# A change to a kernel

A Trainium2 kernel in raw Bass. Each change is traced through the code before it is run; then its result is given, and at the end why.

## The inputs

From the reference program:

~~~python
D_MODEL = 1024
BATCH = 1
SEQ = 128
DEPTH = 2
DEC_BATCH = 1
DEC_SEQ = 256
PAST_LEN = 128
GRID_W = 64
N_MIXERS = 2
EPS = 1e-6
N_MOD = 9
D_FF = 2816
FFN_RES = 0.5
D_RNN = 1280
RG_BLOCKS = 10
RG_BLOCK = D_RNN // RG_BLOCKS
CONV_W = 4
CONV_PAD_L = (CONV_W - 1) // 2
RG_C = 8.0
GLA_HEADS = 4
GLA_QK = D_MODEL // 2
GLA_V = D_MODEL
GLA_DK = GLA_QK // GLA_HEADS
GLA_DV = GLA_V // GLA_HEADS
GLA_RANK = 16
GLA_TAU = 16.0
GLA_CHUNK = 32
GLA_IN = 2 * GLA_QK + 2 * GLA_V + 2 * GLA_RANK
kernel_name = "hybrid_rglru_gla_diffusion_step"
~~~

The reference program's inputs, by name, type and shape:

~~~text
x_prompt: float32 [1, 128, 1024]
x_sample: float32 [1, 256, 1024]
c: float32 [1, 1024]
state_rglru: float32 [1, 1, 2, 1280]
state_gla: float32 [1, 1, 2, 4, 128, 256]
c_ctx: float32 [1024]
ada_w: float32 [2, 1024, 9216]
ada_b: float32 [2, 9216]
norm_g: float32 [2, 3, 1024]
ffn_w_in: float32 [2, 2, 1024, 5632]
ffn_w_out: float32 [2, 2, 2816, 1024]
rg_w_in: float32 [1, 1024, 2560]
rg_conv_w: float32 [1, 4, 1280]
rg_conv_b: float32 [1, 1280]
rg_w_a: float32 [1, 2, 10, 128, 128]
rg_b_a: float32 [1, 2, 1280]
rg_w_i: float32 [1, 2, 10, 128, 128]
rg_b_i: float32 [1, 2, 1280]
rg_lambda: float32 [1, 2, 1280]
rg_w_out: float32 [1, 1280, 1024]
gla_w_in: float32 [1, 1024, 3104]
gla_w_g2: float32 [1, 2, 16, 512]
gla_b_g: float32 [1, 2, 512]
gla_norm: float32 [1, 1024]
gla_w_out: float32 [1, 1024, 1024]
final_norm: float32 [1024]
~~~

## The kernel

This version passes the check below. Parts that the changes do not touch are left out, as marked.

~~~python
from contextlib import ExitStack
import numpy as np
import concourse.bass as bass
from concourse import mybir
F32 = mybir.dt.float32
F32R = mybir.dt.float32r
U8 = mybir.dt.uint8
ACT = mybir.ActivationFunctionType
ALU = mybir.AluOpType
P = 128
D = 1024
DC = D // P
# ... lines 13 to 18 stand in the diff
N_MOD = 9
DF = 2816
FC = DF // P
DR = 1280
RC = DR // P
# ... lines 24 to 29 left out
NT = T // P
# ... lines 31 to 38 left out
X_BANK = [0, 1, 2, 3, 0, 1, 0, 1, 0, 1]
X_AFTER_CONV = {4: 1, 5: 2, 6: 5, 7: 6, 8: 7, 9: 8}
B_BANK = [2, 3, 2, 3, 2, 3, 0, 2, 3, 1]
# ... lines 42 to 47 left out
RING = 4
KH = FC // 2
WMAX = KH * P
# ... lines 51 to 81 left out
def build(nc, d):
    ctx = ExitStack()
    def sb(name, shape, dt=F32, scope=None):
        return (scope or ctx).enter_context(nc.sbuf_tensor(name, shape, dt))
    def sem(name):
        return ctx.enter_context(nc.semaphore(name))
    with ctx:
        x = sb("x", [P, DC, T])
        raw = sb("raw", [P, RING, WMAX])
        w_hi_sb = sb("w_hi_sb", [P, RING, WMAX], F32R)
        w_lo_sb = sb("w_lo_sb", [P, RING, WMAX], F32R)
# ... lines 93 to 96 left out
        mod = mod_all[:, :, :].rearrange("p (l j) c -> p l j c", l=2)
        mod_turn = sb("mod_turn", [P, max(ADA_TURN), 2])
        gain = sb("gain", [P, 6, DC, 2])
# ... lines 100 to 107 stand in the diff
        scr = sb("scr", [P, 4, T])
        ss, sq, sq_last = (scr[:, j, :] for j in range(3))
        diag = scr[:, 3, :].rearrange("p (a b) -> p a b", a=NT)
        rstd = sb("rstd", [P, HEADS * NT])
        hbuf_scope = ExitStack()
        h_hi = sb("h_hi", [P, DC, T], F32R, hbuf_scope)
        h_lo = sb("h_lo", [P, DC, T], F32R, hbuf_scope)
        ffn_scope = ExitStack()
        a_hi = sb("a_hi", [P, FC, T], F32R, ffn_scope)
        a_lo = sb("a_lo", [P, FC, T], F32R, ffn_scope)
        ffn_scope.close()
        first_scope = ExitStack()
        ada_first = sb("ada_first", [P, ADA_START, DC * P], F32, first_scope)
# ... lines 121 to 138 stand in the diff
        sr = sb("sr", [P, DC, T], F32, gla_scope)
        bcum = sb("bcum", [P, HEADS, 2, T], F32, gla_scope)
# ... lines 141 to 146 left out
        gla_scope.close()
        og_scope = ExitStack()
        og_lo = sb("og_lo", [P, DC, T], F32R, og_scope)
        sb("og_gap", [P, 2 * DC, T], F32, og_scope)
# ... lines 151 to 167 stand in the diff
        bl = extra[:, at:at + 4 * HEADS].rearrange("p (h j) -> p h j", h=HEADS)
        ebl = extra[:, at + 4 * HEADS:at + 6 * HEADS].rearrange("p (h j) -> p h j", h=HEADS)
# ... lines 170 to 175 stand in the diff
        wz_lo = sb("wz_lo", [P, WZ], F32R, ctx)
        bank = [ctx.enter_context(nc.psum_tensor(f"bank{i}", [P, 512], F32)) for i in range(4)]
        wide = ctx.enter_context(nc.psum_tensor("wide", [P, 1024], F32))
        bank += [wide[:, 0:512], wide[:, 512:1024]]
        bank += [ctx.enter_context(nc.psum_tensor(f"bank{i}", [P, 512], F32)) for i in (6, 7)]
        sum_ps = bank[6][:, 0:NT]
# ... lines 182 to 190 left out
        conv_b = sm("conv_b")
        lam = sm("lam")
        h0 = sm("h0").rearrange("p (d m) -> p d m", d=2)
# ... lines 194 to 199 left out
        masks_loaded = sem("masks_loaded")
        masks_made = sem("masks_made")
# ... lines 202 to 214 left out
        w_used = sem("w_used")
# ... lines 216 to 224 left out
        consts = sem("consts")
# ... lines 226 to 241 left out
        hhi_ready = sem("hhi_ready")
        h_ready = sem("h_ready")
# ... lines 244 to 254 left out
        gate_read = sem("gate_read")
# ... lines 256 to 258 left out
        rg_u = sem("rg_u")
        rg_first = sem("rg_first")
# ... lines 261 to 266 stand in the diff
        rg_yready = sem("rg_yready")
        rgc_ready = sem("rgc_ready")
        gelu_ready = sem("gelu_ready")
# ... lines 270 to 323 left out
            return q // 3, q % 3
        def col_major(ap, q, n):
# ... lines 326 to 331 stand in the diff
            return ap
        ZZ_AT = [(0, 1, 2, 3), (4, 5), (6, 7), ()]
        zz_tmp = [tmp_a[:, 0, 0:T], tmp_a[:, 1, 0:T], ss[:, :], sq[:, :]]
# ... lines 335 to 360 left out
        def _(sp):
# ... lines 362 to 389 left out
            sp.dma_start(extra[:, :], d["c_row"].to_broadcast([P, 2 * D])).then_inc(crow_loaded, 16)
# ... lines 391 to 414 left out
            for m in range(DC):
                sp.wait_ge(h_ready, 8 * 6 + m + 1)
# ... lines 417 to 420 left out
        def _(pool):
            seq = Seq(pool, pool_seq)
# ... lines 423 to 431 stand in the diff
                        pool.wait_ge(ada_used, ADA_RING * i + (first + b - ADA_RING + 1))
                        pool.wait_ge(consts, 1)
# ... lines 434 to 439 left out
            def low_y(m):
# ... lines 441 to 446 stand in the diff
                n_ada += ADA_IN[f]
# ... lines 448 to 459 stand in the diff
                    n = hd * NLEV + l
# ... lines 461 to 471 left out
        def _(pe):
            def tile(out, slot, ks, hi, lo, start, stop, at=0):
                for j, k in enumerate(ks):
                    w = slice((at + j) * P, (at + j + 1) * P)
                    pe.matmul(out, w_hi_sb[:, slot, w], hi[k], start=start and j == 0, stop=False)
                    pe.matmul(out, w_hi_sb[:, slot, w], lo[k], start=False, stop=False)
                    last = pe.matmul(out, w_lo_sb[:, slot, w], hi[k], start=False,
# ... lines 479 to 484 stand in the diff
                for _ in range(n):
                    pe.matmul(out[:, 0:P], ones[:, :], ident, start=True, stop=True)
            def first_sums(q):
                pe.wait_ge(sq_added, (DC - 2) * (q + 1))
                for t in range(NT):
# ... lines 490 to 514 left out
            def spread_factor(q):
                pe.wait_ge(factor_ready, q + 1)
                for t in range(NT):
                    last = pe.matmul(rinv[:, t * P:(t + 1) * P], rstd[:, t:t + 1].to_broadcast([P, P]), ident,
                                     start=True, stop=True)
                last.then_inc(rinv_ready, 1)
            def norm(q):
                norm_sums(q)
                keep_busy(3)
# ... lines 524 to 530 stand in the diff
                    w = slice(k * P, (k + 1) * P)
                    pe.wait_ge(hi_ready, n0 + k + 1)
# ... lines 533 to 549 stand in the diff
                    pe.wait_ge(drained, base)
                    arriving(base, ks, chunks, hi_ready, ready, n0, early, bank, together)
                else:
                    first_tiles()
                with pe.Fori(1, n // RING) as i:
                    for b in range(RING):
                        pe.wait_ge(drained, RING * i + (base + b - RING + 1))
                        pe.wait_ge(w_split, RING * i + (base + b + 1))
                        tile(bank[b][:, 0:T], b, ks, *chunks, True, True).then_inc(w_used, 1)
# ... lines 559 to 570 left out
            def first_tiles():
                def part(k, tiles):
                    w = slice(k * P, (k + 1) * P)
                    pe.wait_ge(hhi_ready, k + 1)
# ... lines 575 to 579 left out
                    pe.wait_ge(h_ready, k + 1)
                    for b in tiles:
                        last = pe.matmul(bank[b][:, 0:T], w_hi_sb[:, b, w], h_chunks[1][k], start=False, stop=k == DC - 1)
                        if k == DC - 1:
                            last.then_inc(w_used, 1)
                three, fourth = range(RING - 1), RING - 1
                pe.wait_ge(consts, 1)
# ... lines 587 to 609 left out
                tile(bank[fourth][:, 0:T], fourth, range(3, DC), *h_chunks, False, True, 3).then_inc(w_used, 1)
            def ffn_out(f):
                base, n = BASE[f"ffn_out{f}"], COUNT[f"ffn_out{f}"]
                with pe.Fori(0, n // RING) as i:
                    for b in range(RING):
# ... lines 615 to 617 left out
                        if b == 1:
                            pe.wait_ge(a_ready, FC * (f + 1))
                        pe.wait_ge(w_split, RING * i + (base + b + 1))
                        tile(bank[t][:, 0:T], b, range(KH * half, KH * half + KH), *a_chunks,
                             half == 0, half == 1).then_inc(w_used, 1)
            def ffn(f, q):
                if q:
                    norm(q)
                one_tile_blocks(f"ffn_in{f}", h_chunks, range(DC), hhi_ready, h_ready, DC * q, DC - 1, RING - 1)
                pe.wait_ge(a_ready, FC * f + KH)
                ffn_out(f)
            ffn(0, 0)
# ... lines 630 to 636 stand in the diff
                pe.wait_ge(w_split, base + n + 1)
                if kind == "g":
                    for mm in gates_of(m):
                        pe.wait_ge(xc_ready, mm + 1)
                        at = 4 * (mm - m)
                        for t, out in enumerate((6, 7, 4, 5)):
                            if mm and t == 0:
# ... lines 644 to 650 stand in the diff
                            else:
                                last.then_inc(gate_done, 1)
                    continue
                if kind == "x":
                    out = X_BANK[m]
                    pe.wait_ge(conv_done, X_AFTER_CONV[m])
                else:
                    out = B_BANK[m]
                    if m in B_AFTER_CONV:
# ... lines 660 to 674 stand in the diff
            base = BASE["gla_qk"]
            pe.wait_ge(drained, base)
            arriving(base, range(DC), h_chunks, hhi_ready, h_ready, DC * 4, DC - 1, bank, RING - 1)
            for k in range(DC):
                w = slice(2 * RANK * k, 2 * RANK * k + P)
                pe.matmul(bank[4][:, 0:T], wz_hi[:, w], h_hi[:, k, :], start=k == 0, stop=False)
                pe.matmul(bank[4][:, 0:T], wz_hi[:, w], h_lo[:, k, :], start=False, stop=False)
                last = pe.matmul(bank[4][:, 0:T], wz_lo[:, w], h_hi[:, k, :], start=False, stop=k == DC - 1)
            last.then_inc(z_done, 1)
            for b in range(RING, DC):
                pe.wait_ge(drained, base + b - RING + 1)
                pe.wait_ge(w_split, base + b + 1)
                tile(bank[b % RING][:, 0:T], b % RING, range(DC), *h_chunks, True, True).then_inc(w_used, 1)
# ... lines 688 to 690 left out
                for u in ZZ_AT[b - RING]:
                    hd, dr = u // 2, u % 2
# ... lines 693 to 696 left out
            def value_part(b, t):
# ... lines 698 to 712 left out
                if t == NT - 1:
                    last.then_inc(w_used, 1)
            def r_part(b, half):
# ... lines 716 to 721 left out
                ks = range(DC // 2 * half, DC // 2 * half + DC // 2)
                last = tile(bank[b % 2][:, 0:T], b % RING, ks, *h_chunks, half == 0, half == 1, ks[0])
                if half:
                    last.then_inc(w_used, 1)
# ... lines 726 to 835 left out
            for k in range(DC):
# ... lines 837 to 845 left out
                for b in range(RING - 1):
                    last = pe.matmul(bank[GLA_OUT_BANK[b]][:, 0:T], w_hi_sb[:, b, w], og_chunks[1][k], start=False,
                                     stop=k == DC - 1)
                    if k == DC - 1:
                        last.then_inc(w_used, 1)
            pe.wait_ge(r_copied, DC)
            for b in range(RING - 1, DC):
# ... lines 853 to 855 left out
                tile(bank[GLA_OUT_BANK[b % RING]][:, 0:T], b % RING, range(DC), *og_chunks, True, True).then_inc(w_used, 1)
# ... lines 857 to 859 left out
        def _(act):
            A = nc.scalar.activation
            seq = Seq(act, act_seq)
            def hi_of(n, i=None, per=0):
# ... lines 864 to 866 left out
                if i is not None or n >= RING:
                    act.wait_ge(w_used, off * RING + (n - RING + 1))
                w = WIDTH[n]
                A(w_hi_sb[:, s, 0:w], raw[:, s, 0:w], ACT.Copy).then_inc(w_hi, 1)
# ... lines 871 to 873 left out
            def norm_stats(q):
                nc.scalar.preload_act_table_set("sqrt_and_others")
                act.wait_ge(x_sample, q)
                A(sq_last[:, TP:T], x[:, DC - 1, TP:T], ACT.Square).then_inc(sq_sample, 1)
                act.wait_ge(x_ready, DC * q)
                A(sq_last[:, 0:TP], x[:, DC - 1, 0:TP], ACT.Square).then_inc(sq_ready, 1)
                norm_std(q)
            def norm_std(q):
                act.wait_ge(sum_done, q + 1)
                A(rstd[:, 0:NT], sum_ps, ACT.Sqrt, bias=eps[:, :], scale=1.0 / D).then_inc(std_ready, 1)
            def first_mods(k):
# ... lines 885 to 889 left out
                A(mod_all[:, k, :], turned[:, k % 4, 32:34], ACT.Identity,
                  bias=ada_b[:, k:k + 1]).then_inc(first_mod, 1)
            def first_high(k):
# ... lines 893 to 897 left out
                last.then_inc(hhi_ready, 1)
            def high_h(q, m):
                layer, j = layer_of(q)
                if m:
                    act.wait_ge(y_ready, DC * q + m + 1)
                else:
# ... lines 904 to 910 stand in the diff
                act.wait_ge(small_loaded, 16)
# ... lines 912 to 920 left out
                act.wait_ge(consts, 2)
# ... lines 922 to 935 left out
            def norm_apply(q, tables):
                nc.scalar.preload_act_table_set(tables)
                if q == 1:
                    act.wait_ge(masks_made, 1)
# ... lines 940 to 946 left out
            def ffn_in(f):
                base = BASE[f"ffn_in{f}"]
                def turn(i, first=FC - 2):
                    off = 0 if i is None else i
                    for p in range(2):
                        pp = first + p if i is None else p
                        act.wait_ge(w_used, off * RING + (base + 2 * pp + 1))
                        A(tmp_b[:, p, 0:T], bank[2 * p][:, 0:T], ACT.Silu).then_inc(silu_ready, 1)
# ... lines 955 to 963 left out
                        act.wait_ge(consts, 1)
                        out = a_hi[:, pp, :] if i is None else \
                            a_hi[:, bass.ds(i * 2 + p, 1), :].rearrange("p a t -> p (a t)")
                        A(out, tmp_a[:, p, 0:T], ACT.Copy).then_inc(ahi_ready, 1)
# ... lines 968 to 980 left out
            def only_weights(name, q=None, per=1):
                for b in range(COUNT[name] - 1):
# ... lines 983 to 985 left out
                    if q == 1 and b == DC:
                        act.wait_ge(masks_loaded, 16)
                        A(masks[:, :, :], mask_in.rearrange("p (a b) -> p a b", a=NLEV), ACT.Copy).then_inc(masks_made, 1)
# ... lines 989 to 1003 left out
            def level_exp(n):
                hd, l = divmod(n, NLEV + 1)
                if l:
# ... lines 1007 to 1011 left out
                    A(e_slot[k % 4], e_slot[k % 4], ACT.Exp, scale=1.0 / TAU).then_inc(e_ready, 1)
# ... lines 1013 to 1030 left out
            def r_gate(b):
                act.wait_ge(w_used, BASE["gla_r"] + b + 1)
                A(sr[:, b, :], bank[b % 2][:, 0:T], ACT.Tanh, scale=0.5).then_inc(r_tanh, 1)
# ... lines 1034 to 1036 left out
            def og_std(n, a, b, ps):
                act.wait_ge(osum_done, n)
                A(rstd[:, a:b], ps, ACT.Sqrt, bias=eps[:, :], scale=1.0 / DV).then_inc(ostd, 1)
# ... lines 1040 to 1042 left out
            A(rgc[:, 5, :], lam, ACT.Abs).then_inc(act_seq, 1)
            seq.n += 1
            seq.wait()
            A(rgc[:, 6, :], rgc[:, 5, :], ACT.Exp, scale=-1.0).then_inc(rgc_ready, 1)
            act.wait_ge(rgc_ready, 2)
            A(rgc[:, 8, :], rgc[:, 7, :], ACT.Ln).then_inc(rgc_ready, 1)
# ... lines 1049 to 1051 left out
            act.wait_ge(rgc_ready, 4)
            def centre_tap(m):
# ... lines 1054 to 1060 stand in the diff
                if m == 3:
                    act.wait_ge(gate_done, GATES_BEFORE[1])
                elif m > 3:
                    act.wait_ge(w_used, base + block_of(m - 3) + 1)
                A(xc_hi[:, m % 3, :], xc[:, m % 4, :], ACT.Copy).then_inc(xchi_ready, 1)
            def gates(m):
                n = block_of(m)
                a, s = a_slot[m % 4], s_slot[m % 4]
# ... lines 1069 to 1097 stand in the diff
            centre_tap(0)
            ahead(base + 0)
# ... lines 1100 to 1198 left out
            act.wait_ge(rg_kept, RC)
            act.dma_start(d["rg_state"], rg_state[:, :, :]).then_inc(state_out, 16)
# ... lines 1201 to 1213 left out
            for b in range(RING, DC):
                n = BASE["gla_qk"] + b
                act.wait_ge(w_used, n + 1)
# ... lines 1217 to 1220 left out
                for u0 in ZZ_AT[b - RING][::2]:
                    made = seq.value()
                    for u in (u0, u0 + 1):
# ... lines 1224 to 1226 left out
                        seq.mark(A(zz_tmp[u % 4], bank[4 + u % 4][:, 0:T], ACT.Abs,
                                   bias=gla_b[:, u % 2, u // 2:u // 2 + 1]))
# ... lines 1229 to 1231 left out
                    for u in (u0, u0 + 1):
                        act.wait_ge(act_seq, made + 3 + u % 2)
                        A(zz_tmp[u % 4], zz_tmp[u % 4], ACT.Ln, bias=1.0).then_inc(sp_ready, 1)
                if b >= DC - 2:
                    level_exp(LEVELS_AT[0][b - DC + 3])
            for s in range(2 * DC):
# ... lines 1238 to 1261 left out
                if s == DC - 1:
                    act.wait_ge(w_used, BASE["gla_r"])
# ... lines 1264 to 1281 left out
        def _(dve):
# ... lines 1283 to 1294 left out
            def take_mods(j0, j1, n, src=None):
                dve.wait_ge(ada_used, n)
                bias = ada_b[:, j0:j1].rearrange("p (j a) -> p j a", a=1).to_broadcast([P, j1 - j0, 2])
# ... lines 1298 to 1315 left out
            def make_gain(q):
                layer, j = layer_of(q)
# ... lines 1318 to 1320 left out
            def make_halfgate(f):
                layer, j = f // 2, 2 * (f % 2)
                seq.step(V.tensor_scalar(halfgate[:, f, :, :], mod[:, layer, (3 * j + 2) * DC:(3 * j + 3) * DC, :],
                                         0.5, None, ALU.mult))
            def norm_stats(q):
                dve.wait_ge(std_ready, q + 1)
                V.reciprocal(rstd[:, 0:NT], rstd[:, 0:NT]).then_inc(factor_ready, 1)
# ... lines 1328 to 1339 left out
            def norm_apply(q):
                dve.wait_ge(rinv_ready, q + 1)
                if q == 6:
                    for m in range(DC):
                        V.scalar_tensor_tensor(y_out[:, m, :], x[:, m, :], final_g[:, m:m + 1], rinv,
                                               ALU.mult, ALU.mult).then_inc(h_ready, 1)
# ... lines 1346 to 1353 left out
            def scaled(q, m):
                if m > 1:
                    dve.wait_ge(h_ready, DC * q + m - 1)
                for t0, n, g in GROUPS if m else reversed(GROUPS):
                    last = V.scalar_tensor_tensor(tmp_a[:, m % 2, t0:t0 + n], x[:, m, t0:t0 + n],
                                                  gain[:, q, m, g:g + 1], rinv[:, t0:t0 + n], ALU.mult, ALU.mult)
                    if m == 0 and g:
                        last.then_inc(y_sample, 1)
                last.then_inc(y_ready, 1)
# ... lines 1363 to 1369 stand in the diff
                dve.wait_ge(hhi_ready, DC * q + m + 1)
                if m == 0:
# ... lines 1372 to 1380 stand in the diff
                dve.wait_ge(row_done, k + 1)
                if k >= 4:
                    dve.wait_ge(first_mod, k - 3)
                V.transpose(turned[:, k % 4, :], mod_bank[k % 3][:, 0:64]).then_inc(row_turned, 1)
            def without_spread(m):
                V.tensor_tensor(xr[:, 2 * m:2 * m + 2, :], x[:, 2 * m:2 * m + 2, :],
                                rinv.rearrange("p (a t) -> p a t", a=1).to_broadcast([P, 2, T]),
                                ALU.mult).then_inc(xr_ready, 2)
            def first_low(k):
                dve.wait_ge(first_mod, k + 1)
                dve.wait_ge(xr_ready, k + 1)
                if k > 1:
                    dve.wait_ge(h_ready, k - 1)
# ... lines 1394 to 1398 left out
                dve.wait_ge(hhi_ready, k + 1)
                V.tensor_tensor(h_lo[:, k, :], tmp_a[:, k % 2, :], h_hi[:, k, :].bitcast(F32),
                                ALU.subtract).then_inc(h_ready, 1)
            def first_phase():
                dve.wait_ge(small_loaded, 16)
                V.scalar_tensor_tensor(gain[:, 5, :, 0], ada_b[:, DC:2 * DC], 1.0, norm_g[:, 0, :],
                                       ALU.add, ALU.mult).then_inc(gain_base, 1)
# ... lines 1406 to 1408 left out
                V.tensor_tensor(tmp_a[:, :, :], tmp_a[:, :, :], first_sq[0], ALU.add).then_inc(sq_added, 3)
                dve.wait_ge(sq_made, 7)
                dve.wait_ge(sq_added, 3)
                V.tensor_tensor(tmp_a[:, :, :], tmp_a[:, :, :], first_sq[2], ALU.add).then_inc(sq_added, 3)
# ... lines 1413 to 1435 left out
            def ffn_in(f, ada=None):
# ... lines 1437 to 1449 left out
                def pair(i, p):
# ... lines 1451 to 1459 left out
                    dve.wait_ge(silu_ready, off * 4 + (FC * f + pp + 1))
                    dve.wait_ge(w_used, off * 2 * RING + (base + 2 * pp + 2))
                    dve.wait_ge(w_split, off * 2 * RING + min(base + 2 * pp + RING + 1, BLOCKS))
                    V.tensor_tensor(tmp_a[:, two, :], tmp_b[:, two, :], bank[2 * two + 1][:, 0:T],
                                    ALU.mult).then_inc(drained, 2)
# ... lines 1465 to 1470 left out
                    dve.wait_ge(ahi_ready, off * 4 + (FC * f + pp + 1))
                    at = slice(pp, pp + 1) if i is None else bass.ds(i * 4 + p, 1)
                    lo, hi = (b[:, at, :].rearrange("p a t -> p (a t)") for b in (a_lo, a_hi))
                    V.tensor_tensor(lo, tmp_a[:, two, :], hi.bitcast(F32), ALU.subtract).then_inc(a_ready, 1)
# ... lines 1475 to 1487 left out
            def add_square(q, m):
                dve.wait_ge(sq_made, (DC - 1) * q + m + 1)
                if m > 1:
                    dve.wait_ge(sq_added, (DC - 2) * q + m - 1)
# ... lines 1492 to 1499 stand in the diff
                last.then_inc(x_ready, 1)
            def ffn_out(f, ada=None):
                base = BASE[f"ffn_out{f}"]
                for b in range(2 * DC):
# ... lines 1504 to 1508 left out
                    if b % 2:
                        m = b // 2
                        dve.wait_ge(w_used, base + b + 1)
# ... lines 1512 to 1519 left out
            def mixer_out(name, layer, q, norm_q, banks):
                base = BASE[name]
                for b in range(DC):
                    dve.wait_ge(w_used, base + b + 1)
# ... lines 1524 to 1531 left out
            def rg_constants():
                dve.wait_ge(rgc_ready, 1)
                V.tensor_scalar(rgc[:, 7, :], rgc[:, 6, :], 1.0, None, ALU.add).then_inc(rgc_ready, 1)
# ... lines 1535 to 1546 left out
                V.tensor_scalar(rgc[:, 0:2, :], sm("gate_b").rearrange("p (a b) -> p a b", a=2), 0.5, None,
                                ALU.mult).then_inc(rgc_ready, 1)
# ... lines 1549 to 1559 left out
            n_ada += ADA_OUT
            base = BASE["rg"]
# ... lines 1562 to 1576 stand in the diff
                    else:
                        last.then_inc(conv_done, 1)
            def low_xc(m):
                dve.wait_ge(xchi_ready, m + 1)
                V.tensor_tensor(xc_lo[:, m % 3, :], xc[:, m % 4, :], xc_hi[:, m % 3, :].bitcast(F32),
                                ALU.subtract).then_inc(xc_ready, 1)
            def gated(m):
# ... lines 1584 to 1591 stand in the diff
                dve.wait_ge(rg_root, m + 1)
                V.scalar_tensor_tensor(s, a_slot[m % 4], 1.0, s, ALU.add, ALU.mult).then_inc(rg_q, 1)
            def driven(m):
                u = u_slot[m % 3]
                dve.wait_ge(rg_q, m + 1)
                dve.wait_ge(rg_p, m + 1)
                V.tensor_tensor(u, u, s_slot[m % 4], ALU.mult).then_inc(rg_u, 1)
# ... lines 1599 to 1610 stand in the diff
                for dr in range(2):
                    t = slice(None, None, -1) if dr else slice(None)
                    V.tensor_tensor_scan(s[:, dr, t], a[:, dr, t], u[:, dr, t], h0[:, 1, m:m + 1] if dr else 0.0,
                                         ALU.mult, ALU.add).then_inc(rg_scanned, 1)
            def both_ways(m):
# ... lines 1616 to 1623 stand in the diff
                V.tensor_tensor(y32[:, m, :], a_slot[m % 4][:, 0, :], gate[:, m, :], ALU.mult).then_inc(rg_yc, 1)
            taps(0)
# ... lines 1626 to 1765 left out
            dve.wait_ge(consts, 4)
            def take_qk(b):
                dve.wait_ge(w_used, BASE["gla_qk"] + b + 1)
                V.tensor_scalar(qk[:, b // 2, b % 2, :], bank[b % RING][:, 0:T], 1.0 if b % 2 else QSCALE, None,
                                ALU.mult).then_inc(drained, 1)
# ... lines 1771 to 1773 left out
            for b in range(RING, DC):
                ahead(BASE["gla_qk"] + b)
                for u0 in ZZ_AT[b - RING][::2]:
# ... lines 1777 to 1779 left out
                    for dr in range(2):
                        dve.wait_ge(sp_ready, u0 + dr + 1)
                        V.tensor_scalar(tmp_b[:, dr, 0:T], bank[4 + (u0 + dr) % 4][:, 0:T], gla_b[:, dr, hd:hd + 1],
                                        0.0, ALU.add, ALU.min).then_inc(zz_drained, 1)
                    made = seq.value()
                    for dr in range(2):
                        dve.wait_ge(zz_drained, u0 + dr + 1)
                        lg = tmp_b[:, dr, 0:T]
                        seq.mark(V.tensor_tensor(lg, lg, zz_tmp[(u0 + dr) % 4], ALU.subtract))
                    for dr in range(2):
                        dve.wait_ge(dve_seq, made + dr + 1)
                        back = slice(None, None, -1) if dr else slice(None)
                        V.tensor_tensor_scan(bcum[:, hd, dr, back], reset[:, :], tmp_b[:, dr, 0:T][:, back],
                                             0.0, ALU.mult, ALU.add).then_inc(b_ready, 1)
# ... lines 1794 to 1798 left out
            def merge(n):
# ... lines 1800 to 1802 left out
                ps = bank[4 + n % 2][:, 0:T]
# ... lines 1804 to 1958 left out
    for dr in range(2):
# ... lines 1960 to 1989 left out
~~~

## The check

Each version is built for the chip and then run in the instruction-level simulator with its race detector on. The run must end, and the outputs must be finite and agree with the reference within bounds. A version can fail by a data race, a semaphore race, a deadlock, NaN or inf, wrong values, a read of memory that it has not written, or a refusal by the build. The simulator fills memory that was never written with NaN and refuses most reads of bytes that still belong to an earlier tile.

## Change 1, to the kernel above

~~~diff
--- before.py
+++ after.py
@@ -13,6 +13,8 @@
 TP, TS = 128, 256
 T = TP + TS
 GROUPS = [(0, TP, 0), (TP, TS, 1)]
+GAP = 2
+TG = T + GAP
 GRID_W = 64
 ROWS = TS // GRID_W
 EPS = 1e-6
@@ -100,8 +102,11 @@
         halfgate = sb("halfgate", [P, 4, DC, 2])
         ones = sb("ones", [P, P])
         eps = sb("eps", [P, 1])
-        rgc = sb("rgc", [P, 12, 2 * RC])
+        sb("rgc_gap", [P, 2 * DC])
         rg_state = sb("rg_state", [P, 2, RC])
+        slot_scope = ExitStack()
+        rg_slots = sb("rg_slots", [P, 4, 2, TG], F32, slot_scope)
+        slot_scope.close()
         tmp_a = sb("tmp_a", [P, 2, T])
         tmp_b = sb("tmp_b", [P, 2, T])
         spare = sb("spare", [P, 8])
@@ -121,18 +126,6 @@
         csil = sb("csil", [P, DC, 32], F32, first_scope)
         turned = sb("turned", [P, 4, 64], F32, first_scope)
         first_scope.close()
-        rg_scope = ExitStack()
-        gate = sb("gate", [P, RC, T], F32, rg_scope)
-        y32 = sb("y32", [P, RC, T], F32, rg_scope)
-        xc = sb("xc", [P, 4, T], F32, rg_scope)
-        xc_hi = sb("xc_hi", [P, 3, T], F32R, rg_scope)
-        xc_lo = sb("xc_lo", [P, 3, T], F32R, rg_scope)
-        rgs = sb("rgs", [P, 7, 2, T], F32, rg_scope)
-        rg_scope.close()
-        rgy_scope = ExitStack()
-        y_hi = sb("y_hi", [P, RC, T], F32R, rgy_scope)
-        y_lo = sb("y_lo", [P, RC, T], F32R, rgy_scope)
-        rgy_scope.close()
         gla_scope = ExitStack()
         qk = sb("qk", [P, HEADS, 2, T], F32, gla_scope)
         vt = sb("vt", [P, NT, HEADS * DV], F32, gla_scope)
@@ -151,17 +144,33 @@
         og_hi = sb("og_hi", [P, DC, T], F32R, og_scope)
         og_scope.close()
         hbuf_scope.close()
+        hg_scope = ExitStack()
+        hg_hi = sb("hg_hi", [P, DC, TG], F32R, hg_scope)
+        hg_lo = sb("hg_lo", [P, DC, TG], F32R, hg_scope)
+        rg_scope = ExitStack()
+        gate = sb("gate", [P, RC, TG], F32, rg_scope)
+        y32 = sb("y32", [P, RC, TG], F32, rg_scope)
+        xc = sb("xc", [P, 4, TG], F32, rg_scope)
+        xc_hi = sb("xc_hi", [P, 3, TG], F32R, rg_scope)
+        xc_lo = sb("xc_lo", [P, 3, TG], F32R, rg_scope)
+        rgs = sb("rgs", [P, 7, 2, TG], F32, rg_scope)
+        rg_scope.close()
+        rgy_scope = ExitStack()
+        y_hi = sb("y_hi", [P, RC, TG], F32R, rgy_scope)
+        y_lo = sb("y_lo", [P, RC, TG], F32R, rgy_scope)
+        rgy_scope.close()
+        hg_scope.close()
         out_scope = ExitStack()
         y_out = sb("y_out", [P, DC, T], F32, out_scope)
         xr = sb("xr", [P, DC, T], F32, out_scope)
         out_scope.close()
         mask_in = y_out[:, :, :].rearrange("p m t -> p (m t)")[:, 0:NLEV * P]
-        sb("span_all", [P, 2 * DC * T + 2 * FC * T], F32, ctx)
+        sb("span_all", [P, 2 * DC * T + 2 * FC * T + P], F32, ctx)
         extra = sb("extra", [P, 2 * D], F32, ctx)
         crow = extra[:, :].rearrange("p (c k) -> p c k", c=2)
-        a_slot = [rgs[:, j, :, :] for j in range(3)] + [tmp_a[:, :, :]]
-        s_slot = [rgs[:, j, :, :] for j in range(3, 6)] + [tmp_b[:, :, :]]
-        u_slot = [rgs[:, 6, :, :]] + [scr[:, j:j + 2, :] for j in (0, 2)]
+        a_slot = [rgs[:, j, :, :] for j in range(3)] + [rg_slots[:, 0, :, :]]
+        s_slot = [rgs[:, j, :, :] for j in range(3, 6)] + [rg_slots[:, 1, :, :]]
+        u_slot = [rgs[:, 6, :, :]] + [rg_slots[:, j, :, :] for j in (2, 3)]
         pst = extra[:, 0:2 * DV].rearrange("p (a b) -> p a b", a=2)
         mst = extra[:, 2 * DV:4 * DV].rearrange("p (a b) -> p a b", a=2)
         at = 4 * DV
@@ -170,6 +179,9 @@
         at += 6 * HEADS
         zT = extra[0:2 * RANK, at:at + T]
         masks = sb("masks", [P, NLEV, P], U8, ctx)
+        rgc_scope = ExitStack()
+        rgc = sb("rgc", [P, 12, 2 * RC], F32, rgc_scope)
+        rgc_scope.close()
         reset = sb("reset", [P, T], F32, ctx)
         WZ = (DC - 1) * 2 * RANK + P
         wz_hi = sb("wz_hi", [P, WZ], F32R, ctx)
@@ -261,6 +273,7 @@
         rg_cut = sem("rg_cut")
         rg_scanned = sem("rg_scanned")
         rg_kept = sem("rg_kept")
+        gap_cleared = sem("gap_cleared")
         rg_sum = sem("rg_sum")
         rg_yc = sem("rg_yc")
         rg_yhi = sem("rg_yhi")
@@ -326,6 +339,10 @@
             if q == 4 and n == TS:
                 return ap.rearrange("p (w r) -> p r w", w=GRID_W)
             return ap
+        def h_out(q):
+            return (hg_hi, hg_lo) if q == 1 else (h_hi, h_lo)
+        def at_of(q, g, t0):
+            return t0 + GAP if q == 1 and g else t0
         def row_major(ap, q, n):
             if q == 4 and n == TS:
                 return ap.rearrange("p (r w) -> p r w", r=ROWS)
@@ -423,9 +440,6 @@
             pool.memset(csil[:, :, :], 0.0).then_inc(csil_cleared, 1)
             pool.memset(ones[:, :], 1.0).then_inc(consts, 1)
             pool.memset(eps[:, :], EPS).then_inc(consts, 1)
-            pool.memset(reset[:, :], 1.0).then_inc(consts, 1)
-            pool.wait_ge(consts, 3)
-            pool.memset(reset[:, :].rearrange("p (n t) -> p n t", t=P)[:, :, 0:1], 0.0).then_inc(consts, 1)
             def ada_run(first, n):
                 with pool.Fori(0, n // ADA_RING) as i:
                     for b in range(ADA_RING):
@@ -441,6 +455,10 @@
                 pool.wait_ge(rg_yhi, m + 1)
                 nc.gpsimd.tensor_tensor(y_lo[:, m, :], y32[:, m, :], y_hi[:, m, :].bitcast(F32),
                                         ALU.subtract).then_inc(rg_yready, 1)
+            def keep_state(m):
+                pool.wait_ge(rg_scanned, 2 * m + 2)
+                ends = s_slot[m % 4].rearrange("p d t -> p (d t)")[:, TP - 1:TG + 1:TG + 1 - TP]
+                nc.gpsimd.tensor_copy(rg_state[:, :, m], ends).then_inc(rg_kept, 1)
             n_ada = ADA_START
             for f in (0, 1, 2):
                 ada_run(n_ada, ADA_IN[f])
@@ -448,12 +466,22 @@
                 if f == 0:
                     pool.wait_ge(w_used, BASE["ffn_out0"])
                     pool.dma_start(mask_in, d["masks"]).then_inc(masks_loaded, 16)
+                    pool.memset(hg_hi[:, :, TP:TP + GAP].bitcast(F32), 0.0).then_inc(gap_cleared, 1)
+                    pool.memset(hg_lo[:, :, TP:TP + GAP].bitcast(F32), 0.0).then_inc(gap_cleared, 1)
                 for n in range(n_ada, n_ada + ADA_OUT):
                     ada_load(n)
                 n_ada += ADA_OUT
                 if f == 0:
                     for m in range(RC):
+                        keep_state(m)
+                        if m >= 3:
+                            low_y(m - 3)
+                    for m in range(RC - 3, RC):
                         low_y(m)
+                    pool.wait_ge(gate_read, 4 * RC)
+                    pool.memset(reset[:, :], 1.0).then_inc(consts, 1)
+                    pool.wait_ge(consts, 3)
+                    pool.memset(reset[:, :].rearrange("p (n t) -> p n t", t=P)[:, :, 0:1], 0.0).then_inc(consts, 1)
             for hd in range(HEADS):
                 pool.wait_ge(b_ready, 2 * hd + 2)
                 for l, s in enumerate(LEVELS):
@@ -479,6 +507,7 @@
                                      stop=stop and j == len(ks) - 1)
                 return last
             h_chunks = ([h_hi[:, k, :] for k in range(DC)], [h_lo[:, k, :] for k in range(DC)])
+            hg_chunks = ([hg_hi[:, k, :] for k in range(DC)], [hg_lo[:, k, :] for k in range(DC)])
             a_chunks = ([a_hi[:, k, :] for k in range(FC)], [a_lo[:, k, :] for k in range(FC)])
             y_chunks = ([y_hi[:, k, :] for k in range(RC)], [y_lo[:, k, :] for k in range(RC)])
             def keep_busy(n, out=bank[7]):
@@ -524,7 +553,7 @@
                 spread_factor(q)
                 if q < 6:
                     keep_busy(6)
-            def arriving(base, ks, chunks, hi_ready, ready, n0, early=5, bank=bank, together=RING):
+            def arriving(base, ks, chunks, hi_ready, ready, n0, early=5, bank=bank, together=RING, width=T):
                 for b in range(together):
                     pe.wait_ge(w_split, base + b + 1)
                 for k in range(early):
@@ -533,17 +562,17 @@
                     if k == 0 and hi_ready is hhi_ready:
                         pe.wait_ge(h_prompt, n0 // DC + 1)
                     for b in range(together):
-                        pe.matmul(bank[b][:, 0:T], w_hi_sb[:, b, w], chunks[0][k], start=k == 0, stop=False)
-                        pe.matmul(bank[b][:, 0:T], w_lo_sb[:, b, w], chunks[0][k], start=False, stop=False)
+                        pe.matmul(bank[b][:, 0:width], w_hi_sb[:, b, w], chunks[0][k], start=k == 0, stop=False)
+                        pe.matmul(bank[b][:, 0:width], w_lo_sb[:, b, w], chunks[0][k], start=False, stop=False)
                     pe.wait_ge(ready, n0 + k + 1)
                     for b in range(together):
-                        pe.matmul(bank[b][:, 0:T], w_hi_sb[:, b, w], chunks[1][k], start=False, stop=False)
+                        pe.matmul(bank[b][:, 0:width], w_hi_sb[:, b, w], chunks[1][k], start=False, stop=False)
                 pe.wait_ge(ready, n0 + len(ks))
                 for b in range(together):
-                    tile(bank[b][:, 0:T], b, ks[early:], *chunks, False, True, early).then_inc(w_used, 1)
+                    tile(bank[b][:, 0:width], b, ks[early:], *chunks, False, True, early).then_inc(w_used, 1)
                 for b in range(together, RING):
                     pe.wait_ge(w_split, base + b + 1)
-                    tile(bank[b][:, 0:T], b, ks, *chunks, True, True).then_inc(w_used, 1)
+                    tile(bank[b][:, 0:width], b, ks, *chunks, True, True).then_inc(w_used, 1)
             def one_tile_blocks(name, chunks, ks, hi_ready, ready, n0, early=5, together=RING):
                 base, n = BASE[name], COUNT[name]
                 if base:
@@ -630,7 +659,8 @@
             norm(1)
             base = BASE["rg"]
             pe.wait_ge(drained, base)
-            arriving(base, range(DC), h_chunks, hhi_ready, h_ready, DC, DC - 1, bank, RING - 1)
+            pe.wait_ge(gap_cleared, 2)
+            arriving(base, range(DC), hg_chunks, hhi_ready, h_ready, DC, DC - 1, bank, RING - 1, TG)
             for n, (kind, m) in enumerate(RG_SEQ):
                 if n < RING:
                     continue
@@ -644,7 +674,7 @@
                                 pe.wait_ge(gate_read, 4 * mm)
                             if mm and t == 2:
                                 pe.wait_ge(rg_p, mm)
-                            last = tile(bank[out][:, 0:T], n % RING, [0], [xc_hi[:, mm % 3, :]], [xc_lo[:, mm % 3, :]],
+                            last = tile(bank[out][:, 0:TG], n % RING, [0], [xc_hi[:, mm % 3, :]], [xc_lo[:, mm % 3, :]],
                                         True, True, at + t)
                             if t == 3 and mm == gates_of(m)[-1]:
                                 last.then_inc(w_used, 1)
@@ -660,15 +690,15 @@
                         pe.wait_ge(conv_done, B_AFTER_CONV[m])
                     else:
                         pe.wait_ge(gelu_ready, B_AFTER_GELU[m])
-                tile(bank[out][:, 0:T], n % RING, range(DC), *h_chunks, True, True).then_inc(w_used, 1)
+                tile(bank[out][:, 0:TG], n % RING, range(DC), *hg_chunks, True, True).then_inc(w_used, 1)
             base = BASE["rg_out"]
             pe.wait_ge(gate_read, 4 * RC)
             pe.wait_ge(rg_p, RC)
-            arriving(base, range(RC), y_chunks, rg_yhi, rg_yready, 0, RC - 2, bank[4:8])
+            arriving(base, range(RC), y_chunks, rg_yhi, rg_yready, 0, RC - 2, bank[4:8], width=TG)
             pe.wait_ge(gelu_ready, RC)
             for b in range(RING, DC):
                 pe.wait_ge(w_split, base + b + 1)
-                tile(bank[b - RING][:, 0:T], b % RING, range(RC), *y_chunks, True, True).then_inc(w_used, 1)
+                tile(bank[b - RING][:, 0:TG], b % RING, range(RC), *y_chunks, True, True).then_inc(w_used, 1)
             ffn(1, 2)
             ffn(2, 3)
             norm(4)
@@ -904,7 +934,7 @@
                     act.wait_ge(y_sample, q + 1)
                 for t0, n, g in GROUPS if m else GROUPS[1:]:
                     shift = mod[:, layer, 3 * j * DC + m, g:g + 1]
-                    last = A(col_major(h_hi[:, m, t0:t0 + n], q, n), row_major(tmp_a[:, m % 2, t0:t0 + n], q, n),
+                    last = A(col_major(h_out(q)[0][:, m, at_of(q, g, t0):at_of(q, g, t0) + n], q, n), row_major(tmp_a[:, m % 2, t0:t0 + n], q, n),
                              ACT.Identity, bias=shift)
                 last.then_inc(hhi_ready, 1)
             def first_phase():
@@ -1054,7 +1084,7 @@
                 act.wait_ge(w_used, base + RG_AT["x", m] + 1)
                 if m >= 4:
                     act.wait_ge(rg_p, m - 3)
-                A(xc[:, m % 4, :], bank[X_BANK[m]][:, 0:T], ACT.Identity, bias=conv_b[:, m:m + 1],
+                A(xc[:, m % 4, :], bank[X_BANK[m]][:, 0:TG], ACT.Identity, bias=conv_b[:, m:m + 1],
                   scale=conv_w[:, m, 1:2]).then_inc(tap_ready, 1)
             def high_xc(m):
                 act.wait_ge(conv_done, m + 1)
@@ -1069,29 +1099,29 @@
                 col = [slice(dr * RC + m, dr * RC + m + 1) for dr in range(2)]
                 for dr in range(2):
                     act.wait_ge(gate_done, GATES_BEFORE[m] + dr + 1)
-                    A(bank[6 + dr][:, 0:T], bank[6 + dr][:, 0:T], ACT.Tanh, bias=rgc[:, 0, col[dr]],
+                    A(bank[6 + dr][:, 0:TG], bank[6 + dr][:, 0:TG], ACT.Tanh, bias=rgc[:, 0, col[dr]],
                       scale=0.5).then_inc(tanh_a, 1)
                 for dr in range(2):
                     if dr == 1 and m == gates_of(RG_SEQ[n][1])[-1]:
                         act.wait_ge(w_used, base + n + 1)
                     else:
                         act.wait_ge(gate_done, GATES_BEFORE[m] + 3 + dr)
-                    A(bank[4 + dr][:, 0:T], bank[4 + dr][:, 0:T], ACT.Tanh, bias=rgc[:, 1, col[dr]],
+                    A(bank[4 + dr][:, 0:TG], bank[4 + dr][:, 0:TG], ACT.Tanh, bias=rgc[:, 1, col[dr]],
                       scale=0.5).then_inc(tanh_i, 1)
                     act.wait_ge(tanh_a, 2 * m + dr + 1)
                     if m >= 4:
                         act.wait_ge(rg_yc, m - 3)
                         act.wait_ge(rg_kept, m - 3)
-                    A(a[:, dr, :], bank[6 + dr][:, 0:T], ACT.Exp, bias=rgc[:, 2, col[dr]],
+                    A(a[:, dr, :], bank[6 + dr][:, 0:TG], ACT.Exp, bias=rgc[:, 2, col[dr]],
                       scale=rgc[:, 2, col[dr]]).then_inc(gate_read, 1)
-                    A(s[:, dr, :], bank[6 + dr][:, 0:T], ACT.Tanh, bias=rgc[:, 4, col[dr]],
+                    A(s[:, dr, :], bank[6 + dr][:, 0:TG], ACT.Tanh, bias=rgc[:, 4, col[dr]],
                       scale=rgc[:, 4, col[dr]]).then_inc(gate_read, 1)
             def root(m):
                 act.wait_ge(gate_read, 4 * m + 4)
                 A(s_slot[m % 4], s_slot[m % 4], ACT.Sqrt, scale=0.25).then_inc(rg_root, 1)
             def gelu(m):
                 act.wait_ge(w_used, base + RG_AT["b", m] + 1)
-                A(gate[:, m, :], bank[B_BANK[m]][:, 0:T], ACT.Gelu_apprx_tanh).then_inc(gelu_ready, 1)
+                A(gate[:, m, :], bank[B_BANK[m]][:, 0:TG], ACT.Gelu_apprx_tanh).then_inc(gelu_ready, 1)
             def high_y(m):
                 act.wait_ge(rg_yc, m + 1)
                 A(y_hi[:, m, :], y32[:, m, :], ACT.Copy).then_inc(rg_yhi, 1)
@@ -1363,7 +1393,7 @@
                 if m == 0:
                     layer, j = layer_of(q)
                     dve.wait_ge(y_ready, DC * q + 1)
-                    V.tensor_scalar(h_hi[:, 0, 0:TP], tmp_a[:, 0, 0:TP], mod[:, layer, 3 * j * DC, 0:1], None,
+                    V.tensor_scalar(h_out(q)[0][:, 0, 0:TP], tmp_a[:, 0, 0:TP], mod[:, layer, 3 * j * DC, 0:1], None,
                                     ALU.add).then_inc(h_prompt, 1)
             def low(q, m):
                 layer, j = layer_of(q)
@@ -1372,9 +1402,10 @@
                     dve.wait_ge(h_prompt, q + 1)
                 for t0, n, g in GROUPS:
                     shift = mod[:, layer, 3 * j * DC + m, g:g + 1]
-                    last = V.scalar_tensor_tensor(col_major(h_lo[:, m, t0:t0 + n], q, n),
+                    at = at_of(q, g, t0)
+                    last = V.scalar_tensor_tensor(col_major(h_out(q)[1][:, m, at:at + n], q, n),
                                                   row_major(tmp_a[:, m % 2, t0:t0 + n], q, n), shift,
-                                                  col_major(h_hi[:, m, t0:t0 + n].bitcast(F32), q, n),
+                                                  col_major(h_out(q)[0][:, m, at:at + n].bitcast(F32), q, n),
                                                   ALU.add, ALU.subtract)
                 last.then_inc(h_ready, 1)
             def turn_row(k):
@@ -1492,8 +1523,9 @@
                 V.tensor_tensor(ss[:, :], ss[:, :], sq[:, :], ALU.add).then_inc(sq_added, 1)
             def update_x(m, q, bk, scale_of):
                 for t0, n, g in reversed(GROUPS):
+                    at = at_of(q, g, t0)
                     last = V.scalar_tensor_tensor(row_major(x[:, m, t0:t0 + n], q, n),
-                                                  col_major(bank[bk][:, t0:t0 + n], q, n), scale_of(m, g),
+                                                  col_major(bank[bk][:, at:at + n], q, n), scale_of(m, g),
                                                   row_major(x[:, m, t0:t0 + n], q, n), ALU.mult, ALU.add)
                     if m == DC - 1 and g:
                         last.then_inc(x_sample, 1)
@@ -1562,15 +1594,11 @@
             taken = Seq(dve, conv_step)
             def taps(m):
                 dve.wait_ge(tap_ready, m + 1)
-                out, ps = xc[:, m % 4, :], bank[X_BANK[m]][:, 0:T]
-                out3, ps3 = (v.rearrange("p (a b) -> p a b", a=NT) for v in (out, ps))
+                out, ps = xc[:, m % 4, :], bank[X_BANK[m]][:, 0:TG]
                 for k in (0, 2, 3):
                     s = k - 1
                     w = conv_w[:, m, k:k + 1]
-                    to, fr = (slice(1, P), slice(0, P - 1)) if s < 0 else (slice(0, P - s), slice(s, P))
-                    V.scalar_tensor_tensor(out3[:, :, to], ps3[:, :, fr], w, out3[:, :, to], ALU.mult, ALU.add)
-                    to = slice(2 * P, 2 * P + 1) if s < 0 else slice(2 * P - s, 2 * P)
-                    fr = slice(2 * P - 1, 2 * P) if s < 0 else slice(2 * P, 2 * P + s)
+                    to, fr = (slice(1, TG), slice(0, TG - 1)) if s < 0 else (slice(0, TG - s), slice(s, TG))
                     last = V.scalar_tensor_tensor(out[:, to], ps[:, fr], w, out[:, to], ALU.mult, ALU.add)
                     if k < 3:
                         taken.step(last)
@@ -1584,8 +1612,8 @@
                 dve.wait_ge(tanh_i, 2 * m + 2)
                 if m >= 3:
                     dve.wait_ge(rg_scanned, 2 * m - 4)
-                ti = wide[:, :].rearrange("p (a b) -> p a b", a=2)[:, :, 0:T]
-                xs = xc[:, m % 4:m % 4 + 1, :].to_broadcast([P, 2, T])
+                ti = wide[:, :].rearrange("p (a b) -> p a b", a=2)[:, :, 0:TG]
+                xs = xc[:, m % 4:m % 4 + 1, :].to_broadcast([P, 2, TG])
                 V.scalar_tensor_tensor(u_slot[m % 3], ti, 1.0, xs, ALU.add, ALU.mult).then_inc(rg_p, 1)
             def coefficient(m):
                 s = s_slot[m % 4]
@@ -1599,12 +1627,13 @@
             def from_state(m):
                 u, a = u_slot[m % 3], a_slot[m % 4]
                 dve.wait_ge(rg_u, m + 1)
-                V.scalar_tensor_tensor(u[:, 0, TP:TP + 1], a[:, 0, TP:TP + 1], h0[:, 0, m:m + 1],
-                                       u[:, 0, TP:TP + 1], ALU.mult, ALU.add).then_inc(rg_first, 1)
+                at = slice(TP + GAP, TP + GAP + 1)
+                V.scalar_tensor_tensor(u[:, 0, at], a[:, 0, at], h0[:, 0, m:m + 1],
+                                       u[:, 0, at], ALU.mult, ALU.add).then_inc(rg_first, 1)
             def cut(m):
                 a = a_slot[m % 4].rearrange("p d t -> p (d t)")
                 dve.wait_ge(rg_first, m + 1)
-                V.memset(a[:, TP:TP + T:T - 1], 0.0).then_inc(rg_cut, 1)
+                V.memset(a[:, TP + GAP:TP + TG:TG - GAP - 1], 0.0).then_inc(rg_cut, 1)
             def scans(m):
                 u, a, s = u_slot[m % 3], a_slot[m % 4], s_slot[m % 4]
                 dve.wait_ge(rg_cut, m + 1)
@@ -1616,8 +1645,6 @@
                 s = s_slot[m % 4]
                 dve.wait_ge(rg_scanned, 2 * m + 2)
                 V.tensor_tensor(a_slot[m % 4][:, 0, :], s[:, 0, :], s[:, 1, :], ALU.add).then_inc(rg_sum, 1)
-                ends = s.rearrange("p d t -> p (d t)")[:, TP - 1:T + 1:T + 1 - TP]
-                V.tensor_copy(rg_state[:, :, m], ends).then_inc(rg_kept, 1)
             def outputs(m):
                 dve.wait_ge(rg_sum, m + 1)
                 dve.wait_ge(gelu_ready, m + 1)
~~~

### Trace

1. The hunks in order.
- Constants GAP=2, TG=386 (T=384).
- `rgc` leaves its place for a 16-float `rgc_gap`. `rg_slots` [P,4,2,386] is laid under `tmp_a`, `tmp_b`, `spare`, `scr`.
- The RG tensors move after `hbuf_scope.close()`, behind new `hg_hi`/`hg_lo`, all TG wide. `span_all` grows by 128 floats. The a/s/u slots are re-pointed.
- `rgc` now shares bytes with `reset`. Semaphore `gap_cleared` is new.
- Helpers `h_out`, `at_of`.
- Pool: the `reset` memsets move late, `keep_state` is added, and so are two gap memsets.
- PE: width parameter, `hg_chunks`, wait on `gap_cleared`, banks 0 to 7 at TG columns.
- ACT: `high_h`, centre tap, gates and gelu at TG.
- DVE: `scaled`/`low` targets, `update_x` offset, plain conv taps, cut and state indices, state copy removed.

2. Bank widths. 386 fp32 is 1544 bytes, below the 2048-byte bank. `wide` views halves of 512, so `[:, :, 0:TG]` fits.

3. Conv taps. For s=-1, output column 130 reads 129, a gap column. For s=2, output 127 reads 129 and output 126 reads 128. If h is zero in columns 128 and 129, those products are zero and the prompt/sample border is right. Inside each group the shift is plain, matching the old block form plus its join at 256. All of this depends on gap columns of h being exactly 0.

4. Scan boundaries. `cut` takes flat indices 130 and 130+383=513; 513-386=127, which is TP-1 in the reverse row. The stop is 514, so both are included. `from_state` works on column 130 before the cut. `ends` takes 127 and 127+259=386, column 0 of row 1, stop 387. All right.

5. Could `keep_state` on Pool deadlock with ACT? Gates(m) wait `rg_kept >= m-3`, that is `keep_state(m-4)`. Before it Pool has run `low_y(m-8)`, needing `high_y(m-8)`. For m=9 that is `high_y(1)`, a lag of eight. ACT's call order is partly left out, but the printed dependences contain no cycle. The overwrite of `s_slot` is covered by `rg_kept` for the copy and by `rg_yc` for the sum. The Trainium skill's GPSIMD page warns of Pool-to-Pool reads across cores; `keep_state` reads DVE data behind `rg_scanned`, so it is not concerned.

6. `rgc` under `reset`: 240 floats against 384. `reset` is written after `gate_read >= 40`, past the last gates read of `rgc`. `consts` goes 1, 2 early, then 3, 4 late; the printed early waits ask for 1 or 2, and DVE's `consts` 4 wait stands in the GLA phase. Closed.

7. `rg_slots` extent: 4·2·386 = 3088 floats. Under it lie 768+768+8+1536 = 3080, so 8 floats reach into `rstd`. Norm 1 has finished with `rstd` before `rinv_ready`, and norm 2 rewrites it. The tail carries no live value during RG.

8. `hg` extent: the pair takes 2·8·386 = 6176 floats against 6144 for `h_hi`+`h_lo`, so `hg_lo[7]` covers 32 floats of `a_hi`. They are written in norm 1, after ffn_out0 has consumed `a_hi`. The gap columns themselves lie at 386k+128 and 3088+386k+128, at most 5919, below 6144, so the early memsets do not touch `a_hi`.

9. Who else uses the bytes of the gaps when they are cleared? Pool writes them after `pool.wait_ge(w_used, BASE["ffn_out0"])`, when ffn_in0's matmuls have finished with `h_hi` and `h_lo`. That closes the PE side. The preceding line on Pool is `pool.dma_start(mask_in, d["masks"]).then_inc(masks_loaded, 16)`.

10. Where is `mask_in`? It is `y_out[...][:, 0:NLEV * P]`. `out_scope` opens after `hg_scope.close()`, and every scope opened since `hbuf_scope` has been closed, so `y_out` starts at the base of `h_hi`, which is also the base of `hg_hi`. ACT's `if q == 1: act.wait_ge(masks_made, 1)` before filling h agrees with that placement. `mask_in` covers floats 0 to 128·NLEV-1. The definition of NLEV is left out, but `for l, s in enumerate(LEVELS)` and the `[P, NLEV, P]` masks point to several levels; with NLEV of 2 or more, floats 128 and 129 are inside. More levels take in `hg_hi[1]`'s gap at 514, and so on.

11. Is there an order between the DMA and the memset? No line between them waits for `masks_loaded`. The DMA page of the Trainium skill says that only the full completion semaphore shows that the data has landed; issuing on the same Pool queue does not hold the next instruction. So `pool.memset(hg_hi[:, :, TP:TP + GAP]...)` and the mask DMA write the same bytes unordered.

12. Is the other side ordered? ACT reads all of `mask_in` after `act.wait_ge(masks_loaded, 16)`, in block 8 of ffn_out0's `only_weights`. That wait says nothing of `gap_cleared`, and Pool does not wait for `masks_made`. The memset and this read are unordered too. PE's `pe.wait_ge(gap_cleared, 2)` orders only PE's later reads.

13. Consequences in value. If the DMA lands last, `hg_hi` gap columns hold mask values and the conv border of step 3 is wrong. If the memset lands last, columns 0 and 1 of mask level 1 are zeroed. Either order also damages the result, but the unordered pair exists on every schedule.

14. Remaining places. Writes to `h_out(1)` by DVE and ACT skip columns 128 and 129, so they neither repair nor disturb the gaps. `update_x` uses `at_of(q,...)`, giving 130 only for q=1. SBUF growth is about 0.5 KiB from `span_all` plus small shifts; `rgc` gives up 224 floats, 896 bytes, so the total does not rise.

15. Weighing: layout, scan, convolution and counts hold. The fault is the gap memset issued directly behind a DMA into aliased bytes, with neither a wait on `masks_loaded` nor one on `masks_made`. The forecast is a data race reported by the detector, ahead of any value comparison; the only unseen support is that NLEV exceeds 1.

Verdict before the run: it fails with a data race (chance of passing: 5 in 100).

### Result

The version failed with a data race.

~~~text
RaceCondition: Single-core race (core 0)
WRITE(hg_hi) without proper synchronization with prior op WRITE(y_out) that updates masks_loaded to 16, but this WRITE only waited on masks_loaded >= 0. The prior op is SDMA packets on SWDGE queue 0 (qPoolDynamic) engines 0,1,2,3,4,5,6,7,8,9,10,11,12,13,14,15 (#32 on engine 0).
Prior Instruction I-846 :  PL DMACopy wait:S[w_used]>=44 out=[dt.float32@y_out_set:[[3072, 128], [1, 896]]] in=[dt.float32@in_masks_set:[[896, 128], [1, 896]]] queue=qPoolDynamic mode=Copy oob_is_err=True cce_op=AluOpType.bypass single_packet=False ant_dge_precooked=False  update:S[masks_loaded]+=16
Current Instruction I-847 :  PL Memset out=[dt.float32@hg_hi_set+128:[[3088, 128], [386, 8], [1, 2]]] mode=Const constant=0  update:S[gap_cleared]++1
~~~

## Trying a fix

Steps 9 to 12 found it: I-846 is the Pool DMA into `mask_in`, 896 floats from the base of `y_out`; I-847 is the `hg_hi` memset at float 128, with no wait on `masks_loaded`. A repair needs `masks_made`, after ACT's read, and must not hold back the `ada_load` calls that follow.

~~~diff
--- before.py
+++ after.py
@@ -467,10 +467,11 @@
                     pool.wait_ge(w_used, BASE["ffn_out0"])
                     pool.dma_start(mask_in, d["masks"]).then_inc(masks_loaded, 16)
-                    pool.memset(hg_hi[:, :, TP:TP + GAP].bitcast(F32), 0.0).then_inc(gap_cleared, 1)
-                    pool.memset(hg_lo[:, :, TP:TP + GAP].bitcast(F32), 0.0).then_inc(gap_cleared, 1)
                 for n in range(n_ada, n_ada + ADA_OUT):
                     ada_load(n)
                 n_ada += ADA_OUT
                 if f == 0:
+                    pool.wait_ge(masks_made, 1)
+                    pool.memset(hg_hi[:, :, TP:TP + GAP].bitcast(F32), 0.0).then_inc(gap_cleared, 1)
+                    pool.memset(hg_lo[:, :, TP:TP + GAP].bitcast(F32), 0.0).then_inc(gap_cleared, 1)
                     for m in range(RC):
                         keep_state(m)
~~~

ACT raises `masks_made` after waiting for `masks_loaded` at 16 and reading `mask_in`, so the wait orders both memsets behind the DMA and the read. The `ada_load` calls of ffn_out0 are issued first, so the wait should close no cycle with their consumers. `gap_cleared` still reaches 2 before PE reads the gaps. The remaining risk is a fault that the first one hid, in the shared slots, in `rgc` under `reset`, or in left-out lines. Chance of passing: 77 in 100.

The patched version read memory that it had not written, or went out of bounds.

~~~text
RuntimeError: Attempt to read data for sbuf tensor extra (id: 60) accessed memory that's potentially conflicting with
  - rgs (line 87, 
~~~

### A second try, on top of the first

The mask race is gone, and a space fault that it hid now shows. The message, cut after `rgs`, says that a read of `extra` meets bytes of `rgs`. From the base of `hg_hi`, the pair takes 6176 floats, then `gate` and `y32` 3860 each, `xc` 1544, `xc_hi` and `xc_lo` 1158 each, `rgs` 5404: 23160 in all. `span_all` reserves 23168, so only 8 floats are spare. If tensors start at multiples of 32 bytes, which is likely, `gate` and `y32` are padded by 4 floats each and `xc_hi` and `xc_lo` by 2 each. `rgs` then ends at 23172, and its last 4 floats, in `u_slot[0]`, lie in `extra`. The `+ P` that the change put into `span_all` ignored that padding. A repair has to reserve more there, which moves `extra` clear of every tensor laid under the span.

~~~diff
--- before.py
+++ after.py
@@ -166,5 +166,5 @@
         out_scope.close()
         mask_in = y_out[:, :, :].rearrange("p m t -> p (m t)")[:, 0:NLEV * P]
-        sb("span_all", [P, 2 * DC * T + 2 * FC * T + P], F32, ctx)
+        sb("span_all", [P, 2 * DC * T + 2 * FC * T + P + 4 * RANK], F32, ctx)
         extra = sb("extra", [P, 2 * D], F32, ctx)
         crow = extra[:, :].rearrange("p (c k) -> p c k", c=2)
~~~

With `RANK` at 16 the span becomes 23232 floats, 60 past the padded end of `rgs`, enough for 64-byte starts too. The span has then grown by 192 floats while `rgc` gave up 224, so the total stays below that of the passing kernel. The other overlays keep their places: `y_hi` and `y_lo` match `gate` and `y32`, padding included. What remains is a later fault in the deferred `reset` or in the shared slots. Chance of passing: 83 in 100.

The patched version passed the check.

The run confirms both edits together; the first run's race report was gone before the span grew. The patch cures both faults, though it was not run on a chip. The gap clearing is given up as early work: it now waits for ACT's mask copy. The 32-byte starts remain an inference, since only the sum of padding and spare floats was tested. That an earlier wait could hold back `ada_load`'s consumers rested partly on left-out lines. No other printed place needs mending.

## Why change 1 failed

The rule of the first fault is in the Trainium skill's DMA page: a DMA's bytes have landed only once its full completion count has arrived. Before the change nothing wrote the gap columns separately, and ACT's writes into these bytes stood behind `masks_made`. That one wait orders the memsets after both the DMA and ACT's read.

The second rule is one of space: a reservation laid over closed scopes has to reach the end of the longest of them, padding included, unless the tail that runs past it meets no live value. Before the change the RG tensors took 16896 floats behind `h_hi` and `h_lo`, exactly the 2·FC·T of `a_hi` and `a_lo`, and each size was a multiple of 8 floats. A width of 386 broke both.

A chip is exposed too, since the engine does not hold the memset for the DMA. If mask data lands last, the convolution border reads it instead of zero. If the memset falls between the DMA and ACT's copy, mask entries are lost. Values on a chip: not run.

The trace in hindsight. The forecast of a data race was right. Steps 10 and 11 decided it: the shared base, then the missing wait.

Step 13 is false in "Either order also damages the result". If the DMA lands, ACT copies the masks and the memset comes after that, the gaps are zero and the masks intact. "If the memset lands last, columns 0 and 1 of mask level 1 are zeroed" holds only ahead of ACT's copy, and then floats 514 and 515 lose level 4's columns 2 and 3 as well.

Step 15's "layout, scan, convolution and counts hold" is false for the layout, as the second run shows. Step 8 sized the `hg` pair and step 14 the total, but no step added up the RG tensors against `span_all`.

Step 10 rested on a left-out NLEV; the message's 896 floats give 7. Step 12 placed ACT's copy in ffn_out0 partly by left-out lines. Its second pair, memset against ACT's read, is absent from the patched version through `masks_made`.

To carry over. When a write is added behind a DMA, on the same queue or another, work out the byte extents of both under all their overlaid names. If they meet, look for what orders the write after the DMA's full count and after the last reader of its data; one wait on a reader that itself waited for the full count gives both. When overlaid tensors are widened, add up the whole scope with its padding against the reservation that stands over it.
